# A change to a kernel

A Trainium2 kernel in raw Bass. Each change is traced through the code before it is run; then its result is given, and at the end why.

## The inputs

From the reference program:

~~~python
D_MODEL = 1024
BATCH = 1
SEQ = 1024
DEPTH = 1
ATTN_HEADS = 4
HEAD_DIM = 64
V_DIM = 2 * HEAD_DIM
ATTN_WIDTH = ATTN_HEADS * V_DIM
QK_WIDTH = ATTN_HEADS * 2 * HEAD_DIM
POOL_WINDOWS = (2, 4, 8, 16)
POOL_GROUPS = len(POOL_WINDOWS)
POOL_GROUP_DIM = 128
POOL_WIDTH = POOL_GROUPS * POOL_GROUP_DIM
N_BRANCHES = 2
GATE_WIDTH = N_BRANCHES * D_MODEL
IN_COLS = 2 * QK_WIDTH + ATTN_WIDTH + POOL_WIDTH + GATE_WIDTH
D_FF = 4 * D_MODEL
BLOCK_Q = 128
EPS = 1e-6
NEG_BIG = -1e30
kernel_name = "hybrid_diffattn_pool_gated_block"
_drawn_inputs = setup_inputs
def setup_inputs(seed: int = 0) -> dict:
    key = jax.random.key(seed)
    ks = jax.random.split(key, 20)
    f = jnp.float32
    nrm = lambda k, shape, s: jax.random.normal(k, shape, f) * s
    return {
        "x": jax.random.normal(ks[0], (BATCH, SEQ, D_MODEL), f),
        "norm1_g": 1.0 + nrm(ks[1], (DEPTH, D_MODEL), 0.1),
        "w_in": nrm(ks[2], (DEPTH, D_MODEL, IN_COLS), D_MODEL ** -0.5),
        "b_gate": nrm(ks[3], (DEPTH, GATE_WIDTH), 0.1),
        "q_norm_g": 1.0 + nrm(ks[4], (DEPTH, HEAD_DIM), 0.1),
        "k_norm_g": 1.0 + nrm(ks[5], (DEPTH, HEAD_DIM), 0.1),
        "lam_params": nrm(ks[6], (DEPTH, 4, HEAD_DIM), 0.1),
        "subln_g": 1.0 + nrm(ks[7], (DEPTH, V_DIM), 0.1),
        "pool_w": nrm(ks[8], (DEPTH, POOL_GROUPS, POOL_GROUP_DIM, POOL_GROUP_DIM), POOL_GROUP_DIM ** -0.5),
        "pool_scale": 1.0 + nrm(ks[9], (DEPTH, POOL_WIDTH), 0.1),
        "w_up_attn": nrm(ks[10], (DEPTH, ATTN_WIDTH, D_MODEL), ATTN_WIDTH ** -0.5),
        "w_up_pool": nrm(ks[11], (DEPTH, POOL_WIDTH, D_MODEL), POOL_WIDTH ** -0.5),
        "w_o": nrm(ks[12], (DEPTH, D_MODEL, D_MODEL), D_MODEL ** -0.5),
        "norm2_g": 1.0 + nrm(ks[13], (DEPTH, D_MODEL), 0.1),
        "w_mlp_in": nrm(ks[14], (DEPTH, D_MODEL, D_FF), D_MODEL ** -0.5),
        "w_mlp_out": nrm(ks[15], (DEPTH, D_FF, D_MODEL), D_FF ** -0.5),
    }
def setup_inputs(seed=0):
    import zlib
    import numpy as np
    out = dict(_drawn_inputs(seed))
    spreads = {}
    factors = {}
    for name, (base, spread) in spreads.items():
        noise = np.random.default_rng([zlib.crc32(name.encode()), seed]).standard_normal(out[name].shape)
        drawn = base * np.exp(spread * noise) if base else spread * noise
        out[name] = __import__('jax').numpy.asarray(drawn.astype(out[name].dtype))
    for name, factor in factors.items():
        out[name] = (out[name] * factor).astype(out[name].dtype)
    return out
~~~

## The kernel

This version passes the check below. Parts that the changes do not touch are left out, as marked.

~~~python
from contextlib import ExitStack
import concourse.bass as bass
from concourse import mybir
F32 = mybir.dt.float32
F32R = mybir.dt.float32r
ALU = mybir.AluOpType
ACT = mybir.ActivationFunctionType
AX = mybir.AxisListType
P = 128
KB = 1024
def trunk_layer(nc, x, norm1_g, w_in, b_gate, q_norm_g, k_norm_g, lam_params, subln_g,
                pool_w, pool_scale, w_up_attn, w_up_pool, w_o, norm2_g, w_mlp_in, w_mlp_out, y):
    _, SEQ, D = x.shape
    HEAD = q_norm_g.shape[1]
    VDIM = subln_g.shape[1]
    HEADS = w_up_attn.shape[1] // VDIM
    GROUPS = pool_w.shape[1]
    FF = w_mlp_in.shape[2]
# ... lines 19 to 22 left out
    T = SEQ // P
    KD = D // P
    HT = SEQ // 2
# ... lines 26 to 31 left out
    HALVES = (slice(0, HT), slice(HT, SEQ))
# ... lines 33 to 37 left out
    w_o_v = w_o.rearrange("l (k p) c -> (l p) k c", p=P)
# ... lines 39 to 41 left out
    with ExitStack() as ctx:
        BASE = 1152
        arena_used = []
        def at(name, kb, shape, dt=F32):
            off = BASE + int(kb * KB)
            size = 4
            for n in shape[1:]:
                size *= n
            arena_used.append(off + size)
            return nc.alloc_sbuf_tensor_at(name, shape, dt, offset=off)
        def both(name, kb, shape, apart):
            return (at(name + "_hi", kb, shape, F32R), at(name + "_lo", kb + apart, shape, F32R))
        featT = both("featT", 0, [P, KD, SEQ], 32)
# ... lines 55 to 79 left out
        mergedT = at("mergedT", 128, [P, KD, SEQ])
        gate = at("gate", 208, [P, 2, SEQ])
        ORDER = (4, 0, 5, 1, 6, 2, 7, 3)
        QK, QN = KD // 2, T // 2
        PAIRS = FF // (2 * P)
        QUARTERS = PAIRS // 4
        res = [at(f"res{i}", kb, [P, D]) for i, kb in enumerate((208, 212, 200))]
        g2_row = at("g2_row", 144, [P, D])
        a21_f = at("a21_f", 148, [P, QK, P])
        s1_f = at("s1_f", 150, [P, QK, P])
        h2_row = at("h2_row", 152, [P, D])
        s2_f = at("s2_f", 156, [P, QK, P])
        s34_f = at("s34_f", 158, [P, QK, P])
        comb2 = both("comb2", 64, [P, QK, HT], 8)
        comb3 = both("comb3", 80, [P, QK, HT], 8)
# ... lines 95 to 102 stand in the diff
        acc = at("acc", 0, [P, T, D])
        shared = at("shared", 32, [P, QN, HT])
        s_raw = [at(f"s_raw{i}", kb, [P, 4, HT]) for i, kb in enumerate((160, 40, 48))]
        s_lo = [at(f"s_lo{i}", kb, [P, 4, HT], F32R) for i, kb in enumerate((160, 40, 48))]
        s_hi = [at(f"s_hi{i}", kb, [P, 4, HT], F32R) for i, kb in enumerate((168, 56, 64))]
        o_hi = [at(f"o_hi{i}", kb, [P, 4, HT], F32R) for i, kb in enumerate((176, 72, 80))]
        O_PLACES = ((184, 88, 96, 200), (128, 136, 144, 152))
        o_raw = [[at(f"o_raw{i}_{j}", kb, [P, 4, HT]) for j, kb in enumerate(places)] for i, places in enumerate(O_PLACES)]
# ... lines 111 to 117 left out
        res_store = nc.dram_tensor("res_store", [T, P, D], F32, kind="Internal").ap()
        BLOCK = 1024
# ... lines 120 to 124 left out
        slots = [(slot_hi[:, i], slot_lo[:, i]) for i in range(4)]
# ... lines 126 to 151 left out
        bank = ctx.enter_context(nc.psum_tensor("bank", [P, 8, 512], F32))
        PROJ, TA, TB, OUT = 4, 5, 6, 7
        sems = {}
        def sem(name):
            sems[name] = ctx.enter_context(nc.semaphore(name))
            return sems[name]
# ... lines 158 to 161 left out
        res_out = [sem(f"res_out{i}") for i in range(3)]
        pair_in = [sem(f"pair_in{i}") for i in range(2)]
        u_out = [sem(f"u_out{i}") for i in range(7)]
        acc_in = [sem(f"acc_in{i}") for i in range(2)]
        s_in = [sem(f"s_in{i}") for i in range(3)]
        o_in = [[sem(f"o_in{i}_{j}") for j in range(4)] for i in range(2)]
        vec_in, lam_sem, g1_in, g2_in, y_out = sem("vec_in"), sem("lam_sem"), sem("g1_in"), sem("g2_in"), sem("y_out")
# ... lines 169 to 174 left out
        (proj_full, proj_free, qk_squared, qk_summed, qk_mean, qk_inv, qk_normed, v_hi, v_ready,
         ta_full, ta_hi, ta_free, tb_full, tb_hi, tb_free, score_full, max_ready, exp_ready, recip_ready,
         coef_ready, w_tok_ready, out_full, out_part, out_free, a_squared, a_mean, a_inv, a_scaled,
         a_normed) = (sem(n) for n in (
# ... lines 179 to 182 left out
        masked = sem("masked")
        wide_step = sem("wide_step")
        (pool_step, pooled_ready, pooled_hi, pooled_split, mix_full, mix_hi, mix_split, gate_full, gate_ready,
# ... lines 186 to 192 stand in the diff
             "h2_hi", "h2_f", "h2_lo"))
        t_f, t_hi, t_ready, p_done, first_copied, up_sum, relu_done, u_ready, s_ready = (sem(n) for n in (
            "t_f", "t_hi", "t_ready", "p_done", "first_copied", "up_sum", "relu_done", "u_ready", "s_ready"))
        o_f, d_hi, d_lo, d_tile, d_added, v_moved, folded, y_ready = (sem(n) for n in (
            "o_f", "d_hi", "d_lo", "d_tile", "d_added", "v_moved", "folded", "y_ready"))
        def wait(eng, s, value):
            if not isinstance(value, int) or value > 0:
                eng.wait_ge(s, value)
        def apart(eng):
            eng.sem_inc(passed, 1)
# ... lines 203 to 216 left out
        PIECES = (1, 1, 2)
        POOL_W, WO, MLP0 = 4 * HEADS + 4, 3 * KD + 18, 3 * KD + 26
        def tile_block(d, i):
            return 4 * HEADS + 1 + i if isinstance(d, int) and d == 0 else 3 * d + 18 + i
        GROUP_ORDER = (0, 1, 3, 2)
# ... lines 222 to 232 stand in the diff
            return 8 * (s // 2) + 3 * (s % 2)
        def count_f(s):
            return 4 * (s // 2) + s % 2
        def count_lo(s):
            return 7 * (s // 2) + 2 * (s % 2)
        QUARTER = ((slice(0, QK), slice(0, P)), (slice(0, QK), slice(P, 2 * P)),
# ... lines 239 to 246 stand in the diff
        DOWN = 7 * QUARTERS
        def o_source(n):
# ... lines 249 to 257 left out
        def _(sp):
            def load(r, src, number, parts=8, behind=4, pieces=1):
                wait(sp, w_ready, number - behind)
                if not isinstance(number, int):
                    apart(sp)
                dst, n = k4(raw[r][:], parts), parts // pieces
                for i in range(pieces):
                    sp.dma_start(dst[:, n * i:n * i + n], src[:, n * i:n * i + n]).then_inc(raw_in[r], 16)
# ... lines 266 to 291 left out
            sp.dma_start(lam_in[:].rearrange("p a b -> p (a b)"),
                         lam_params.rearrange("l a b -> l (a b)").to_broadcast([P, 4 * HEAD])).then_inc(lam_sem, 16)
# ... lines 294 to 297 left out
            load(3, w_in_v[:, :, X0 + (GROUPS - 1) * P:X0 + GROUPS * P], 4)
            with sp.Fori(1, HEADS) as h:
                load_head(h)
            load_tile(0, 4)
            sp.wait_ge(w_ready, POOL_W - 4)
# ... lines 303 to 325 stand in the diff
                sp.dma_start(res_store[ORDER[s]], res[s % 3][:]).then_inc(res_out[s % 3], 16)
                if s + 3 < T:
                    sp.wait_ge(h2_ready, s + 1)
                    sp.wait_ge(res_out[s % 3], 16 * (s // 3 + 1))
                    load_res(s + 3)
                if s == 5:
                    sp.wait_ge(h2_ready, s + 1)
                    sp.wait_ge(res_out[2], 32)
                    load_pair(1)
            def store_u(q, p, tile):
                sp.dma_start(u_store[q, p], tile[:]).then_inc(u_out[q], 16)
            def load_s(n):
                c, q = divmod(n, 7)
                sp.wait_ge(u_out[q], 16 * 4 * (c + 1))
                wait(sp, d_tile, 4 * (n - 2))
                sp.dma_start(s_raw[n % 3][:], u_store[q, 4 * c:4 * c + 4].rearrange("q p c -> p q c")).then_inc(s_in[n % 3], 16)
            def load_o(c, b):
                rows = mlp_out_v[:, 8 * c:8 * c + 8, :].rearrange("p (q two) c -> p two q c", two=2)
# ... lines 344 to 377 stand in the diff
                store_u(D3, p, s_tile[3])
            for i in range(7):
                sp.wait_ge(u_out[i], 16 * PAIRS)
            for n in range(2, DOWN):
                c, i = divmod(n, 7)
                if c + 1 < QUARTERS and 2 <= i < 6:
                    wait(sp, d_tile, 28 * c)
                    load_o(c + 1, (3, 1, 0, 2)[i - 2])
# ... lines 386 to 395 left out
        def _(pool):
# ... lines 397 to 464 left out
            with pool.Fori(1, HEADS) as h:
                head(h)
            head(HEADS)
# ... lines 468 to 478 stand in the diff
            for p in range(PAIRS):
                pool.wait_ge(u_ready, 4 * p + 2)
                wait(pool, u_out[1], 16 * p)
                pool.tensor_tensor(s_tile[0][:], u11[:], u21[:], ALU.subtract).then_inc(s_ready, 1)
                pool.wait_ge(u_ready, 4 * p + 3)
                wait(pool, u_out[4], 16 * p)
                pool.tensor_tensor(s_tile[1][:], u21[:], u22[:], ALU.add).then_inc(s_ready, 1)
                pool.wait_ge(s_ready, 4 * p + 2)
                wait(pool, u_out[5], 16 * p)
                pool.tensor_tensor(s_tile[2][:], u11[:], s_tile[1][:], ALU.subtract).then_inc(s_ready, 1)
# ... lines 489 to 492 left out
            def o_sums(c, ks):
                b11, b12, b21, b22 = o_raw[c % 2]
# ... lines 495 to 513 left out
            last = 28 * (QUARTERS - 1)
# ... lines 515 to 525 left out
        def _(act):
            def split_hi(number, r, loads, slot, used=None, used_n=0, width=BLOCK):
                act.wait_ge(raw_in[r], 16 * loads)
                if used is not None:
                    wait(act, used, used_n)
                nc.scalar.activation(slot[0][:, 0:width], raw[r][:, 0:width], ACT.Copy).then_inc(w_hi, 1)
# ... lines 532 to 667 left out
            def next_tile(d, i):
                used = (gate_full, 4 * d + 2 * i + 2) if i < 2 else (up_full, 4 * d + 4)
                split_hi(3 * d + 21 + i, i, PIECES[i] * (HEADS + 2 + d), slots[i], *used)
# ... lines 671 to 699 left out
            with act.Fori(1, KD) as d:
                for g in range(2):
                    gates(d, g, 0)
                    if g == 0:
# ... lines 704 to 745 stand in the diff
                par = p % 2
                src = (pair_f[par][:, P5], pair_f[par][:, P4], b_quarter(p, 0), pair_f[par][:, P6], b_quarter(p, 2),
                       pair_f[par][:, P7], b_quarter(p, 3))[i]
                act.wait_ge(pair_in[par], 16 * (p // 2 + 1))
# ... lines 750 to 773 stand in the diff
                act.wait_ge(up_sum, 7 * p + (3, 5, 6, 7)[i])
                nc.scalar.activation(c[:], c[:], ACT.Relu).then_inc(relu_done, 1)
                act.wait_ge(relu_done, 4 * p + i + 1)
                if p == 0:
                    act.wait_ge(h2_lo, 28)
                else:
                    if i != 1:
                        act.wait_ge(u_out[(D1, None, D4, D2)[i]], 16 * p)
                    act.wait_ge(s_ready, 4 * (p - 1) + (3, 2, 2, 4)[i])
                nc.scalar.activation(u_tile[i][:], c[:], ACT.Square).then_inc(u_ready, 1)
            def down_hi(n):
# ... lines 785 to 808 stand in the diff
                    act.wait_ge(relu_done, 4 * (p - 1) + 1)
                nc.scalar.activation(c11[:], bank[:, product_bank(p, P1), :], ACT.Copy).then_inc(first_copied, 1)
                relu_square(p, 0)
# ... lines 812 to 821 stand in the diff
            def split_lo(number, r, slot, width=BLOCK):
                dve.wait_ge(w_hi, number)
                nc.vector.tensor_tensor(slot[1][:, 0:width], raw[r][:, 0:width], slot[0][:, 0:width],
                                        ALU.subtract).then_inc(w_ready, 1)
# ... lines 826 to 832 left out
            def x_lo(t):
                for b in range(2):
                    dve.wait_ge(xT_hi, 2 * t + b + 1)
                    dst = (slice(None), slice(4 * b, 4 * b + 4), slice(t * P, (t + 1) * P))
# ... lines 837 to 1023 left out
            def next_tile(d, i):
                split_lo(3 * d + 21 + i, i, slots[i])
            def merge(d, br, i, n):
                half = HALVES[i]
                dve.wait_ge(up_full, 4 * d + n + 1)
                dve.wait_ge(gate_ready, 4 * d + 2 * br + i + 1)
                nc.vector.tensor_tensor(gate[:, br, half], gate[:, br, half], bank[:, up_bank(d, 2 * br + i), :],
                                        ALU.mult).then_inc(gated, 1)
                if br == 1:
                    dve.wait_ge(gated, 4 * d + n + 1)
                    nc.vector.tensor_tensor(mergedT[:, bass.ds(d, 1), half], gate[:, 0:1, half],
                                            gate[:, 1:2, half], ALU.add).then_inc(merged_ready, 1)
# ... lines 1036 to 1052 left out
            mix_lo_part(2)
            next_tile(0, 1)
            merge(0, 0, 0, 0)
# ... lines 1056 to 1113 stand in the diff
                dve.wait_ge(r_inv, s + 1)
                dve.wait_ge(res_ready, 2 * s + 2)
# ... lines 1116 to 1139 stand in the diff
                if n % 7 == 0:
                    wait(dve, d_tile, 4 * (n - 6))
                if n == 1:
                    dve.wait_ge(u_ready, 4 * PAIRS)
                if n % 7 == D3 and n > 1:
                    dve.wait_ge(o_f, 4 * (n // 7) + 3)
                if n % 7 == D6:
                    dve.wait_ge(o_f, 4 * (n // 7) + 4)
                nc.vector.tensor_tensor(o_low(n)[:], o_source(n)[:], o_hi[n % 3][:], ALU.subtract).then_inc(d_lo, 1)
# ... lines 1149 to 1177 stand in the diff
                else:
                    down_lo_o(0)
                    down_lo_s(0)
# ... lines 1181 to 1187 stand in the diff
                    dve.wait_ge(relu_done, 4 * (p - 1) + 4)
                    dve.wait_ge(u_ready, 4 * (p - 1) + 4)
                up_add(1, c21, p6, c11)
                dve.wait_ge(up_sum, 7 * p + 1)
# ... lines 1192 to 1216 stand in the diff
                c11_t, c12_t = acc[:, t, HALVES[0]], acc[:, t, HALVES[1]]
                c21_t, c22_t = acc[:, QN + t, HALVES[0]], acc[:, QN + t, HALVES[1]]
# ... lines 1219 to 1221 left out
                if c == 0 and i in (D1, D7):
                    nc.vector.tensor_copy(v if i == D1 else p7, src).then_inc(d_added, 1)
# ... lines 1224 to 1236 left out
                dst = (v, c12_t, p7, v, c21_t, c22_t, c11_t)[i]
                mm = nc.vector.tensor_tensor(dst, dst, src, ALU.add)
# ... lines 1239 to 1249 left out
        def _(pe):
            def passes(out, pairs, start=True, stop=True):
                steps = [(a, b) for (ah, al), (bh, bl) in pairs for a, b in ((ah, bh), (al, bh), (ah, bl))]
                for i, (a, b) in enumerate(steps):
                    mm = nc.tensor.matmul(out, a, b, start=start and i == 0, stop=stop and i == len(steps) - 1)
# ... lines 1255 to 1257 left out
            ALL = slice(None)
# ... lines 1259 to 1418 left out
            def up_projection(d, br, i):
# ... lines 1420 to 1430 left out
                src = (attnT, mixT)[br]
# ... lines 1432 to 1456 left out
            with pe.Fori(1, KD) as d:
                for g in range(2):
                    gates(d, g, 0)
                    gates(d, g, 1)
# ... lines 1461 to 1471 stand in the diff
                for k in range(KD):
# ... lines 1473 to 1515 stand in the diff
                    else:
                        pe.wait_ge(up_sum, 7 * last_p + SUM_FREES[last_i])
# ... lines 1518 to 1527 stand in the diff
                if n == 0:
                    pe.wait_ge(up_sum, 7 * (PAIRS - 1) + SUM_FREES[P5])
                    pe.wait_ge(first_copied, PAIRS)
                if n == 1:
                    pe.wait_ge(up_sum, 7 * PAIRS)
                right = (o_hi[n % 3], o_low(n))
                left = (s_hi[n % 3], s_lo[n % 3])
                for t in range(QN):
                    if n > 1:
                        pe.wait_ge(d_added, 4 * (n - 2) + t + 1)
                    cols = slice(t * P, (t + 1) * P)
# ... lines 1539 to 1558 left out
~~~

## The check

Each version is built for the chip and then run in the instruction-level simulator with its race detector on. The run must end, and the outputs must be finite and agree with the reference within bounds. A version can fail by a data race, a semaphore race, a deadlock, NaN or inf, wrong values, a read of memory that it has not written, or a refusal by the build. The simulator fills memory that was never written with NaN and refuses most reads of bytes that still belong to an earlier tile.

## Change 1, to the kernel above

~~~diff
--- before.py
+++ after.py
@@ -95,8 +95,8 @@
         comb4 = both("comb4", 128, [P, QK, HT], 8)
         pair_raw = [at(f"pair_raw{i}", 192 + 8 * i, [P, KD, 2 * P]) for i in range(2)]
         pair_hi = [at(f"pair_hi{i}", kb, [P, 7, QK, P], F32R) for i, kb in enumerate((160, 96))]
-        pair_lo = [at(f"pair_lo{i}", kb + 14, [P, 7, QK, P], F32R) for i, kb in enumerate((160, 96))]
-        pair_f = [at(f"pair_f{i}", kb + 14, [P, 7, QK, P]) for i, kb in enumerate((160, 96))]
+        pair_lo = [at(f"pair_lo{i}", kb + 16, [P, 7, QK, P], F32R) for i, kb in enumerate((160, 96))]
+        pair_f = [at(f"pair_f{i}", kb + 16, [P, 7, QK, P]) for i, kb in enumerate((160, 96))]
         c11, c21, c22, c12 = (at(f"c{n}", kb, [P, HT]) for n, kb in ((11, 208), (21, 210), (22, 212), (12, 214)))
         u_tile = [at(f"u_tile{i}", 144 + 2 * i, [P, HT]) for i in range(4)]
         s_tile = [at(f"s_tile{i}", 152 + 2 * i, [P, HT]) for i in range(4)]
@@ -186,7 +186,7 @@
          up_full, gated, merged_ready) = (sem(n) for n in (
              "pool_step", "pooled_ready", "pooled_hi", "pooled_split", "mix_full", "mix_hi", "mix_split",
              "gate_full", "gate_ready", "up_full", "gated", "merged_ready"))
-        m_first = sem("m_first")
+        wo_left = sem("wo_left")
         (m_hi, m_split, wo_full, res_ready, r_squared, r_mean, r_inv, h2_ready, h2T_full, h2_hi, h2_f,
          h2_lo) = (sem(n) for n in (
              "m_hi", "m_split", "wo_full", "res_ready", "r_squared", "r_mean", "r_inv", "h2_ready", "h2T_full",
@@ -222,11 +222,11 @@
         def window_of(g):
             return wide_window[g][g % 2] if g in POOL_GROUPS else window[g]
         def gate_bank(d, g, i):
-            return (4, 0, 1, 2)[2 * g + i] if isinstance(d, int) else 2 * g + i
+            return (4, 0, 1, 2)[2 * g + i] if isinstance(d, int) and d == 0 else 2 * g + i
         def mix_bank(n, i):
             return (6 if n % 2 == 0 else 4) + i
         def up_bank(d, n):
-            return (3, 0, 6, 7)[n] if isinstance(d, int) else 4 + n
+            return (3, 0, 6, 7)[n] if isinstance(d, int) and d == 0 else 4 + n
         def k4(ap, n):
             return ap.rearrange("p (k c) -> p k c", k=n)
         def count_hi(s):
@@ -239,8 +239,23 @@
                    (slice(QK, KD), slice(0, P)), (slice(QK, KD), slice(P, 2 * P)))
         def b_quarter(p, q):
             return pair_raw[p % 2][(slice(None),) + QUARTER[q]]
+        WO_SLOT = (0, 1, 3, 2, 4, 5, 6, 7)
+        def wo_leaves(eng, p, i):
+            left = (1, 2, 4, 3)[i // 2] if p == 0 else i // 2 + 1
+            if left == 4:
+                eng.wait_ge(wo_full, 2 * T - 1 + p)
+            else:
+                eng.wait_ge(wo_left, 3 * p + left)
+        def turn(p, i):
+            if p == 0:
+                return i + 1 if i < 2 else i + 3
+            if p == 1:
+                return i + 3 if i < 2 else i + 8
+            return 7 * p + i + 1
+        def h2_bank(s, b):
+            return (5, 4)[b] if s == T - 1 else 4 + 2 * (s % 2) + b
         def product_bank(p, i):
-            return (7 * p + i) % 8
+            return (6, 1, 2, 3, 4, 5, 2)[i] if p == 0 else (7 * p + i) % 8
         P5, P4, P1, P6, P2, P7, P3 = range(7)
         D1, D3, D7, D6, D4, D5, D2 = range(7)
         SUM_FREES = {P5: 6, P4: 5, P6: 1, P2: 3, P7: 4, P3: 7}
@@ -303,23 +318,28 @@
             sp.dma_start(k4(raw[3][:, 0:GROUPS * P], GROUPS), pool_w_v).then_inc(raw_in[3], 16)
             with sp.Fori(1, KD) as d:
                 load_tile(d, 3)
-            for b in range(8):
-                k = 2 * (b % 4)
-                c0 = (b // 4) * 512
-                load(b % 4, w_o_v[:, k:k + 2, c0:c0 + 512], WO + b, parts=2, behind=3 if b < 4 else 4,
-                     pieces=2 if b == 2 else 1)
+            def load_wo(b, r, behind, pieces=1):
+                k, c0 = 2 * (b % 4), (b // 4) * 512
+                load(r, w_o_v[:, k:k + 2, c0:c0 + 512], WO + b, parts=2, behind=behind, pieces=pieces)
             def load_res(s):
                 sp.dma_start(res[s % 3][:], x_rows[ORDER[s]]).then_inc(res_in[s % 3], 16)
             def load_pair(p):
                 sp.dma_start(pair_raw[p % 2][:], mlp_in_v[:, :, 2 * p * P:2 * (p + 1) * P]).then_inc(pair_in[p % 2], 16)
+            load_wo(0, 0, 3)
+            load_wo(1, 1, 3)
+            load_wo(2, 3, 4)
+            load_wo(3, 2, 4, pieces=2)
+            load_wo(4, 0, 4)
+            load_wo(5, 1, 4)
+            load_wo(6, 3, 4)
             sp.wait_ge(merged_ready, 2 * KD)
             load_res(0)
+            load_wo(7, 2, 4)
+            sp.wait_ge(m_split, KD)
+            sp.dma_start(g2_row[:], norm2_g.to_broadcast([P, D])).then_inc(g2_in, 16)
             load_res(1)
             sp.wait_ge(w_ready, WO + 7)
             load_res(2)
-            sp.wait_ge(m_split, T - 1)
-            sp.wait_ge(m_first, 2)
-            sp.dma_start(g2_row[:], norm2_g.to_broadcast([P, D])).then_inc(g2_in, 16)
             load_pair(0)
             for s in range(T):
                 sp.wait_ge(res_ready, 2 * s + 2)
@@ -344,34 +364,35 @@
                 sp.dma_start(o_raw[c % 2][b][:], rows[:, b // 2, :, HALVES[b % 2]]).then_inc(o_in[c % 2][b], 16)
             for p in range(PAIRS):
                 if p + 2 < PAIRS:
-                    sp.wait_ge(t_ready, 7 * (p + 1))
+                    sp.wait_ge(t_ready, turn(p, P3))
                     load_pair(p + 2)
                 if p == PAIRS - 1:
+                    sp.wait_ge(p_done, turn(p, P1))
+                    load_s(1)
+                    sp.wait_ge(p_done, turn(p, P6))
+                    load_o(0, 2)
+                    sp.wait_ge(p_done, turn(p, P2))
+                    load_s(2)
+                sp.wait_ge(u_ready, 4 * p + 1)
+                store_u(D1, p, u_tile[0])
+                if p == PAIRS - 2:
                     sp.wait_ge(t_ready, 7 * PAIRS)
-                    sp.wait_ge(p_done, 7 * (PAIRS - 1))
+                    sp.wait_ge(p_done, turn(p, P3))
                     load_o(0, 0)
                     load_s(0)
                     load_o(0, 3)
-                sp.wait_ge(u_ready, 4 * p + 1)
-                store_u(D1, p, u_tile[0])
+                if p == PAIRS - 1:
+                    sp.wait_ge(p_done, turn(p, P7))
+                    load_o(0, 1)
+                    for i in range(3):
+                        sp.wait_ge(res_out[i], 16 * (3 - i // 2))
+                    for t in range(T):
+                        sp.dma_start(acc[:, t, :], res_store[t]).then_inc(acc_in[t // QN], 16)
                 sp.wait_ge(u_ready, 4 * p + 3)
                 store_u(D4, p, u_tile[2])
                 for i, q in enumerate((D7, D5, D6)):
                     sp.wait_ge(s_ready, 4 * p + 1 + i)
                     store_u(q, p, s_tile[i])
-                if p == PAIRS - 1:
-                    sp.wait_ge(p_done, 7 * p + P7 + 1)
-                    load_o(0, 1)
-                    sp.wait_ge(p_done, 7 * PAIRS)
-                    load_s(1)
-                    load_s(2)
-                    for i in range(3):
-                        sp.wait_ge(res_out[i], 16 * (3 - i // 2))
-                    for t in range(QN):
-                        sp.dma_start(acc[:, t, :], res_store[t]).then_inc(acc_in[0], 16)
-                    load_o(0, 2)
-                    for t in range(QN, T):
-                        sp.dma_start(acc[:, t, :], res_store[t]).then_inc(acc_in[1], 16)
                 sp.wait_ge(u_ready, 4 * p + 4)
                 store_u(D2, p, u_tile[3])
                 sp.wait_ge(s_ready, 4 * p + 4)
@@ -468,11 +489,6 @@
             pool.wait_ge(out_full, T * HEADS)
             wide_sums(3, range(1, 3))
             wide_sums(2, range(3))
-            first_cols = slice(ORDER[0] * P, (ORDER[0] + 1) * P)
-            for i, tiles in enumerate((slice(0, KD - 1), slice(KD - 1, KD))):
-                pool.wait_ge(m_hi, i + 1)
-                pool.tensor_tensor(featT[1][:, tiles, first_cols], mergedT[:, tiles, first_cols],
-                                   featT[0][:, tiles, first_cols], ALU.subtract).then_inc(m_first, 1)
             for s in range(T):
                 x_inverse(s, r_squared, r_mean, r_inv)
             u11, u21, u22, u12 = u_tile
@@ -704,42 +720,37 @@
                         next_tile(d - 1, 2)
                     gates(d, g, 1)
                     next_tile(d, g)
-            def merged_hi(s, tiles=slice(0, KD)):
-                cols = slice(ORDER[s] * P, (ORDER[s] + 1) * P)
-                nc.scalar.activation(featT[0][:, tiles, cols], mergedT[:, tiles, cols], ACT.Copy).then_inc(m_hi, 1)
+            def merged_hi(k):
+                act.wait_ge(merged_ready, 2 * k + 2)
+                nc.scalar.activation(featT[0][:, k, :], mergedT[:, k, :], ACT.Copy).then_inc(m_hi, 1)
+            split_hi(WO + 2, 3, HEADS + 2, slots[WO_SLOT[2]], mix_full, 2 * GROUPS)
             act.wait_ge(gate_full, 4 * KD)
-            act.wait_ge(merged_ready, 2 * (KD - 1))
-            merged_hi(0, slice(0, KD - 1))
-            act.wait_ge(merged_ready, 2 * KD)
-            merged_hi(0, slice(KD - 1, KD))
-            next_tile(KD - 1, 2)
-            split_hi(WO + 3, 3, HEADS + 2, slots[3], mix_full, 2 * GROUPS)
-            act.wait_ge(up_full, 4 * KD)
-            raw_loads = [HEADS + KD + 1, HEADS + KD + 1, PIECES[2] * (HEADS + KD + 1), HEADS + 2]
-            for b in range(4):
-                split_hi(WO + 4 + b, b, raw_loads[b] + 1, slots[4 + b])
-            for s in range(1, T):
-                merged_hi(s)
+            for k in range(KD - 1):
+                merged_hi(k)
+            split_hi(WO + 3, 2, PIECES[2] * (HEADS + KD + 1), slots[WO_SLOT[3]], up_full, 4 * KD)
+            merged_hi(KD - 1)
+            for b, (r, loads) in enumerate(((0, HEADS + KD + 2), (1, HEADS + KD + 2), (3, HEADS + 3),
+                                            (2, PIECES[2] * (HEADS + KD + 1) + 1))):
+                split_hi(WO + 4 + b, r, loads, slots[4 + b])
             def copy_hi(dst, src):
                 return nc.scalar.activation(dst, src, ACT.Copy).then_inc(h2_hi, 1)
             def h2_split_hi(s):
                 t = ORDER[s]
                 cols = slice(t * P, (t + 1) * P)
-                b0, b1 = (k4(bank[:, 4 + 2 * (s % 2) + b, :], 4) for b in range(2))
+                b0, b1 = (k4(bank[:, h2_bank(s, b), :], 4) for b in range(2))
                 f = count_f(s)
                 act.wait_ge(h2T_full, 2 * s + 1)
                 if s % 2 == 0:
-                    wait(act, h2_f, f - 2)
+                    wait(act, h2_f, f - 1)
                     copy_hi(a21_f[:], b0)
-                    act.wait_ge(h2T_full, 2 * s + 2)
-                    copy_hi(featT[0][:, 0:QK, cols], b1)
                     act.wait_ge(h2_f, f + 1)
                     copy_hi(featT[0][:, QK:KD, cols], s1_f[:])
+                    copy_hi(featT[0][:, 0:QK, cols], b1)
                 else:
                     copy_hi(featT[0][:, 0:QK, cols], b0)
                     act.wait_ge(h2T_full, 2 * s + 2)
                     copy_hi(featT[0][:, QK:KD, cols], b1)
-                    for i, (pair, src) in enumerate(((comb3, s34_f), (comb2, s2_f), (comb4, s34_f))):
+                    for i, (pair, src) in enumerate(((comb2, s2_f), (comb3, s34_f), (comb4, s34_f))):
                         act.wait_ge(h2_f, f + 1 + i)
                         copy_hi(pair[0][:, :, cols], src[:])
             def t_split_hi(p, i):
@@ -750,24 +761,28 @@
                 if i in (P5, P6, P4, P7):
                     act.wait_ge(t_f, 4 * p + {P5: 1, P6: 2, P4: 3, P7: 4}[i])
                 if p > 1:
-                    act.wait_ge(p_done, 7 * (p - 2) + i + 1)
+                    act.wait_ge(p_done, turn(p - 2, i))
+                else:
+                    wo_leaves(act, p, i)
                 nc.scalar.activation(pair_hi[par][:, i], src, ACT.Copy).then_inc(t_hi, 1)
             for s in range(T):
                 if s == 0:
-                    act.wait_ge(m_split, T - 1)
-                    act.wait_ge(m_first, 2)
+                    act.wait_ge(m_split, KD)
                 if s == T - 1:
-                    act.wait_ge(wo_full, 2 * T - 1)
-                    t_split_hi(0, 0)
+                    t_split_hi(0, P5)
+                    t_split_hi(0, P4)
                 if s > 0:
                     h2_split_hi(s - 1)
+                if s == T - 1:
+                    t_split_hi(1, P5)
                 act.wait_ge(res_ready, 2 * s + 2)
                 wait(act, r_squared, s)
                 nc.scalar.activation(h2_row[:], res[s % 3][:], ACT.Square, accum_out=x_ss[:, s:s + 1]).then_inc(r_squared, 1)
-            for i in (1, 2, 3):
+            t_split_hi(1, P4)
+            for i in (P1, P6, P2):
                 t_split_hi(0, i)
             h2_split_hi(T - 1)
-            for i in (4, 5, 6):
+            for i in (P7, P3):
                 t_split_hi(0, i)
             def relu_square(p, i):
                 c = (c11, c21, c22, c12)[i]
@@ -785,24 +800,24 @@
                 c, i = divmod(n, 7)
                 wait(act, d_tile, 4 * (n - 2))
                 if n == 1:
-                    act.wait_ge(p_done, 7 * (PAIRS - 1) + P6 + 1)
+                    act.wait_ge(p_done, turn(PAIRS - 1, P6))
                 if i in (D1, D3, D2):
                     act.wait_ge(o_in[c % 2][{D1: 0, D3: 3, D2: 2}[i]], 16 * (c // 2 + 1))
                 else:
                     act.wait_ge(o_f, 4 * c + {D7: 1, D5: 2, D6: 3, D4: 4}[i])
                 nc.scalar.activation(o_hi[n % 3][:], o_source(n)[:], ACT.Copy).then_inc(d_hi, 1)
                 if n == 1:
-                    act.wait_ge(p_done, 7 * PAIRS)
+                    act.wait_ge(p_done, turn(PAIRS - 1, P2))
                 act.wait_ge(s_in[n % 3], 16 * (n // 3 + 1))
                 nc.scalar.activation(s_hi[n % 3][:], s_raw[n % 3][:], ACT.Copy).then_inc(d_hi, 1)
             for p in range(PAIRS):
                 more = p + 1 < PAIRS
                 if more:
-                    for i in range(5):
+                    for i in range(2 if p == 0 else 0, 5):
                         t_split_hi(p + 1, i)
                 else:
                     down_hi(0)
-                act.wait_ge(p_done, 7 * p + P1 + 1)
+                act.wait_ge(p_done, turn(p, P1))
                 if p == 0:
                     act.wait_ge(res_out[0], 48)
                 else:
@@ -812,10 +827,12 @@
                 if more:
                     t_split_hi(p + 1, 5)
                     t_split_hi(p + 1, 6)
+                else:
+                    down_hi(1)
                 relu_square(p, 1)
                 relu_square(p, 2)
                 relu_square(p, 3)
-            for n in range(1, DOWN):
+            for n in range(2, DOWN):
                 down_hi(n)
         @block.vector
         def _(dve):
@@ -1056,58 +1073,74 @@
             merge(0, 0, 1, 1)
             merge(0, 1, 0, 2)
             merge(0, 1, 1, 3)
-            with dve.Fori(1, KD) as d:
+            def tile_weights(d):
                 next_tile(d - 1, 2)
                 next_tile(d, 0)
                 next_tile(d, 1)
+            with dve.Fori(1, KD - 1) as d:
+                tile_weights(d)
                 for i in range(2):
                     merge(d, 0, i, 2 * i)
                     merge(d, 1, i, 2 * i + 1)
-            next_tile(KD - 1, 2)
-            def merged_lo(s):
-                dst = (slice(None), slice(None), slice(ORDER[s] * P, (ORDER[s] + 1) * P))
-                dve.wait_ge(m_hi, s + 2)
-                nc.vector.tensor_tensor(featT[1][dst], mergedT[dst], featT[0][dst], ALU.subtract).then_inc(m_split, 1)
-            split_lo(WO + 3, 3, slots[3])
-            for b in range(4, 8):
-                split_lo(WO + b, b % 4, slots[b])
-            for s in range(1, T):
-                merged_lo(s)
+            def merged_lo(k):
+                dve.wait_ge(m_hi, k + 1)
+                nc.vector.tensor_tensor(featT[1][:, k, :], mergedT[:, k, :], featT[0][:, k, :], ALU.subtract).then_inc(m_split, 1)
+            last = KD - 1
+            tile_weights(last)
+            split_lo(WO + 2, 3, slots[WO_SLOT[2]])
+            merged_lo(0)
+            merged_lo(1)
+            merge(last, 0, 0, 0)
+            merged_lo(2)
+            merged_lo(3)
+            merge(last, 1, 0, 1)
+            merged_lo(4)
+            merged_lo(5)
+            merge(last, 0, 1, 2)
+            merged_lo(6)
+            merge(last, 1, 1, 3)
+            split_lo(WO + 3, 2, slots[WO_SLOT[3]])
+            merged_lo(last)
+            for b, r in enumerate((0, 1, 3, 2)):
+                split_lo(WO + 4 + b, r, slots[4 + b])
             def add_res(s, i):
                 n = 2 * s + i
                 dve.wait_ge(res_in[s % 3], 16 * (s // 3 + 1))
                 dve.wait_ge(wo_full, n + 1)
                 nc.vector.tensor_tensor(res[s % 3][:, HALVES[i]], res[s % 3][:, HALVES[i]], bank[:, n % 4, :],
                                         ALU.add).then_inc(res_ready, 1)
-            def h2_split_lo(s):
+            def h2_parts(s):
                 t = ORDER[s]
-                cols = slice(t * P, (t + 1) * P)
-                b0, b1 = (k4(bank[:, 4 + 2 * (s % 2) + b, :], 4) for b in range(2))
+                return slice(t * P, (t + 1) * P), *(k4(bank[:, h2_bank(s, b), :], 4) for b in range(2))
+            def bottom_sum(s):
+                cols, b0, b1 = h2_parts(s)
+                dve.wait_ge(h2T_full, 2 * s + 2)
+                dve.wait_ge(h2_hi, count_hi(s) + 1)
+                nc.vector.tensor_tensor(s1_f[:], b1, a21_f[:], ALU.add).then_inc(h2_f, 1)
+            def bottom_lo(s):
+                cols, b0, b1 = h2_parts(s)
+                n = count_hi(s)
+                dve.wait_ge(h2_hi, n + 2)
+                nc.vector.tensor_tensor(featT[1][:, QK:KD, cols], s1_f[:], featT[0][:, QK:KD, cols], ALU.subtract).then_inc(h2_lo, 1)
+                dve.wait_ge(h2_hi, n + 3)
+                nc.vector.tensor_tensor(featT[1][:, 0:QK, cols], b1, featT[0][:, 0:QK, cols], ALU.subtract).then_inc(h2_lo, 1)
+            def top_split_lo(s):
+                cols, b0, b1 = h2_parts(s)
                 n, f = count_hi(s), count_f(s)
-                if s % 2 == 0:
-                    dve.wait_ge(h2_hi, n + 2)
-                    nc.vector.tensor_tensor(featT[1][:, 0:QK, cols], b1, featT[0][:, 0:QK, cols], ALU.subtract).then_inc(h2_lo, 1)
-                    nc.vector.tensor_tensor(s1_f[:], b1, a21_f[:], ALU.add).then_inc(h2_f, 1)
-                    dve.wait_ge(h2_hi, n + 3)
-                    nc.vector.tensor_tensor(featT[1][:, QK:KD, cols], s1_f[:], featT[0][:, QK:KD, cols],
-                                            ALU.subtract).then_inc(h2_lo, 1)
-                else:
-                    dve.wait_ge(h2_hi, n + 1)
-                    nc.vector.tensor_tensor(featT[1][:, 0:QK, cols], b0, featT[0][:, 0:QK, cols], ALU.subtract).then_inc(h2_lo, 1)
-                    nc.vector.tensor_tensor(s34_f[:], b0, a21_f[:], ALU.subtract).then_inc(h2_f, 1)
-                    nc.vector.tensor_tensor(s2_f[:], b0, s1_f[:], ALU.subtract).then_inc(h2_f, 1)
-                    dve.wait_ge(h2_hi, n + 2)
-                    nc.vector.tensor_tensor(featT[1][:, QK:KD, cols], b1, featT[0][:, QK:KD, cols],
-                                            ALU.subtract).then_inc(h2_lo, 1)
-                    dve.wait_ge(h2_hi, n + 3)
-                    nc.vector.tensor_tensor(comb3[1][:, :, cols], s34_f[:], comb3[0][:, :, cols], ALU.subtract).then_inc(h2_lo, 1)
-                    dve.wait_ge(h2_f, f + 2)
-                    dve.wait_ge(h2_lo, count_lo(s) + 3)
-                    nc.vector.tensor_tensor(s34_f[:], b1, s2_f[:], ALU.add).then_inc(h2_f, 1)
-                    dve.wait_ge(h2_hi, n + 4)
-                    nc.vector.tensor_tensor(comb2[1][:, :, cols], s2_f[:], comb2[0][:, :, cols], ALU.subtract).then_inc(h2_lo, 1)
-                    dve.wait_ge(h2_hi, n + 5)
-                    nc.vector.tensor_tensor(comb4[1][:, :, cols], s34_f[:], comb4[0][:, :, cols], ALU.subtract).then_inc(h2_lo, 1)
+                dve.wait_ge(h2_hi, n + 1)
+                nc.vector.tensor_tensor(featT[1][:, 0:QK, cols], b0, featT[0][:, 0:QK, cols], ALU.subtract).then_inc(h2_lo, 1)
+                nc.vector.tensor_tensor(s2_f[:], b0, s1_f[:], ALU.subtract).then_inc(h2_f, 1)
+                nc.vector.tensor_tensor(s34_f[:], b0, a21_f[:], ALU.subtract).then_inc(h2_f, 1)
+                dve.wait_ge(h2_hi, n + 3)
+                nc.vector.tensor_tensor(comb2[1][:, :, cols], s2_f[:], comb2[0][:, :, cols], ALU.subtract).then_inc(h2_lo, 1)
+                nc.vector.tensor_tensor(featT[1][:, QK:KD, cols], b1, featT[0][:, QK:KD, cols], ALU.subtract).then_inc(h2_lo, 1)
+                dve.wait_ge(h2_hi, n + 4)
+                nc.vector.tensor_tensor(comb3[1][:, :, cols], s34_f[:], comb3[0][:, :, cols], ALU.subtract).then_inc(h2_lo, 1)
+                dve.wait_ge(h2_f, f + 1)
+                dve.wait_ge(h2_lo, count_lo(s) + 4)
+                nc.vector.tensor_tensor(s34_f[:], b1, s2_f[:], ALU.add).then_inc(h2_f, 1)
+                dve.wait_ge(h2_hi, n + 5)
+                nc.vector.tensor_tensor(comb4[1][:, :, cols], s34_f[:], comb4[0][:, :, cols], ALU.subtract).then_inc(h2_lo, 1)
             def h2_norm(s):
                 if s == 0:
                     dve.wait_ge(g2_in, 16)
@@ -1116,24 +1149,29 @@
                 wait(dve, h2T_full, 2 * s)
                 nc.vector.scalar_tensor_tensor(h2_row[:], res[s % 3][:], x_rstd[:, s:s + 1], g2_row[:],
                                                ALU.mult, ALU.mult).then_inc(h2_ready, 1)
-            def t_sums(p):
+            def t_sum(p, k):
                 par = p % 2
                 b11, b12, b21, b22 = (b_quarter(p, q) for q in range(4))
                 f = pair_f[par]
+                out = (P5, P6, P4, P7)[k]
                 dve.wait_ge(pair_in[par], 16 * (p // 2 + 1))
                 if p > 1:
-                    dve.wait_ge(p_done, 7 * (p - 1))
-                nc.vector.tensor_tensor(f[:, P5], b12, b11, ALU.subtract).then_inc(t_f, 1)
-                dve.wait_ge(t_f, 4 * p + 1)
-                nc.vector.tensor_tensor(f[:, P6], f[:, P5], b22, ALU.subtract).then_inc(t_f, 1)
-                dve.wait_ge(t_f, 4 * p + 2)
-                nc.vector.tensor_tensor(f[:, P4], b21, f[:, P6], ALU.add).then_inc(t_f, 1)
-                nc.vector.tensor_tensor(f[:, P7], b22, b12, ALU.subtract).then_inc(t_f, 1)
+                    dve.wait_ge(p_done, turn(p - 2, P3))
+                else:
+                    wo_leaves(dve, p, out)
+                if k in (1, 2):
+                    dve.wait_ge(t_f, 4 * p + k)
+                a, b, op = ((b12, b11, ALU.subtract), (f[:, P5], b22, ALU.subtract), (b21, f[:, P6], ALU.add),
+                            (b22, b12, ALU.subtract))[k]
+                nc.vector.tensor_tensor(f[:, out], a, b, op).then_inc(t_f, 1)
+            def t_sums(p):
+                for k in range(4):
+                    t_sum(p, k)
             def t_split_lo(p, i):
                 par = p % 2
                 f = pair_f[par]
                 src = (f[:, P5], f[:, P4], b_quarter(p, 0), f[:, P6], b_quarter(p, 2), f[:, P7], b_quarter(p, 3))[i]
-                dve.wait_ge(t_hi, 7 * p + i + 1)
+                dve.wait_ge(t_hi, turn(p, i))
                 nc.vector.tensor_tensor(pair_lo[par][:, i], src, pair_hi[par][:, i], ALU.subtract).then_inc(t_ready, 1)
             def down_lo_o(n):
                 dve.wait_ge(d_hi, 2 * n + 1)
@@ -1149,29 +1187,46 @@
             def down_lo_s(n):
                 dve.wait_ge(d_hi, 2 * n + 2)
                 nc.vector.tensor_tensor(s_lo[n % 3][:], s_raw[n % 3][:], s_hi[n % 3][:], ALU.subtract).then_inc(d_lo, 1)
-            for s in range(T):
+            for s in range(T - 1):
                 add_res(s, 0)
-                if s == T - 1:
-                    t_sums(0)
+                add_res(s, 1)
+                if s == T - 2:
+                    t_sum(0, 0)
+                    t_sum(0, 1)
+                h2_norm(s)
                 if s > 0:
-                    h2_split_lo(s - 1)
-                if s == T - 1:
-                    t_split_lo(0, 0)
-                add_res(s, 1)
-                if s == T - 1:
-                    t_split_lo(0, 1)
-                h2_norm(s)
-            for i in (2, 3):
+                    if s % 2 == 0:
+                        top_split_lo(s - 1)
+                    else:
+                        bottom_sum(s - 1)
+                        bottom_lo(s - 1)
+            t_sum(0, 2)
+            add_res(T - 1, 0)
+            t_sum(0, 3)
+            t_split_lo(0, P5)
+            t_split_lo(0, P4)
+            bottom_sum(T - 2)
+            t_sum(1, 0)
+            bottom_lo(T - 2)
+            t_sum(1, 1)
+            add_res(T - 1, 1)
+            t_sum(1, 2)
+            t_split_lo(1, P5)
+            t_split_lo(1, P4)
+            h2_norm(T - 1)
+            for i in (P1, P6, P2):
                 t_split_lo(0, i)
-            h2_split_lo(T - 1)
-            for i in (4, 5, 6):
+            top_split_lo(T - 1)
+            for i in (P7, P3):
                 t_split_lo(0, i)
             for p in range(PAIRS):
                 more = p + 1 < PAIRS
                 p5, p4, p1, p6, p2, p7, p3 = (bank[:, product_bank(p, i), :] for i in range(7))
-                if more:
-                    if p == 0:
-                        dve.wait_ge(wo_full, 2 * T)
+                if p == 0:
+                    t_sum(1, 3)
+                    for i in range(2, 5):
+                        t_split_lo(1, i)
+                elif more:
                     t_sums(p + 1)
                     for i in range(5):
                         t_split_lo(p + 1, i)
@@ -1181,7 +1236,7 @@
                 def up_add(i, out, psum, other):
                     nc.vector.tensor_tensor(out[:], psum, other[:], ALU.add).then_inc(up_sum, 1)
                 dve.wait_ge(first_copied, p + 1)
-                dve.wait_ge(p_done, 7 * p + P6 + 1)
+                dve.wait_ge(p_done, turn(p, P6))
                 if p == 0:
                     dve.wait_ge(res_out[0], 48)
                 else:
@@ -1192,25 +1247,26 @@
                 if p == 0:
                     dve.wait_ge(res_out[1], 48)
                 up_add(2, c12, p5, c21)
-                dve.wait_ge(p_done, 7 * p + P2 + 1)
+                dve.wait_ge(p_done, turn(p, P2))
                 up_add(3, c11, p2, c11)
                 if more:
                     t_split_lo(p + 1, 5)
                     t_split_lo(p + 1, 6)
-                dve.wait_ge(p_done, 7 * p + P7 + 1)
+                dve.wait_ge(p_done, turn(p, P7))
                 up_add(4, c22, p7, c21)
                 dve.wait_ge(up_sum, 7 * p + 4)
                 up_add(5, c21, p4, c22)
                 dve.wait_ge(up_sum, 7 * p + 5)
                 up_add(6, c22, p5, c22)
-                dve.wait_ge(p_done, 7 * p + P3 + 1)
+                dve.wait_ge(p_done, turn(p, P3))
                 up_add(7, c12, p3, c12)
-            down_lo_o(1)
+            down_lo_s(1)
             dve.wait_ge(o_in[0][1], 16)
+            dve.wait_ge(p_done, 7 * PAIRS)
             nc.vector.tensor_tensor(o_t3[:], o_raw[0][3][:], o_raw[0][1][:], ALU.subtract).then_inc(o_f, 1)
-            down_lo_s(1)
             dve.wait_ge(o_f, 1)
             nc.vector.tensor_tensor(o_raw[0][1][:], o_raw[0][1][:], o_raw[0][0][:], ALU.subtract).then_inc(o_f, 1)
+            down_lo_o(1)
             def down_add(n, t):
                 c, i = divmod(n, 7)
                 src = bank[:, 4 * (n % 2) + t, :]
@@ -1461,11 +1517,9 @@
                 for i in range(2):
                     up_projection(d, 0, i)
                     up_projection(d, 1, i)
-            def out_projection(s, i):
+            def out_projection(s, i, after=None):
                 n = 2 * s + i
                 cols = slice(ORDER[s] * P, (ORDER[s] + 1) * P)
-                if i == 0:
-                    wait(pe, m_split, s)
                 if s == 0:
                     pe.wait_ge(gate_ready, 4 * KD)
                 wait(pe, res_ready, n - 3)
@@ -1473,43 +1527,55 @@
                     if s == 0:
                         if k % 2 == 0:
                             pe.wait_ge(w_ready, WO + 4 * i + k // 2)
-                        pe.wait_ge(m_first, 1 + (k == KD - 1))
-                    w = (k4(slots[4 * i + k // 2][0], 2), k4(slots[4 * i + k // 2][1], 2))
+                        pe.wait_ge(m_split, k + 1)
+                    slot = slots[WO_SLOT[4 * i + k // 2]]
+                    w = (k4(slot[0], 2), k4(slot[1], 2))
                     mm = passes(bank[:, n % 4, :], [(cut(featT, ALL, k, cols), cut(w, ALL, k % 2))],
                                 start=k == 0, stop=k == KD - 1)
+                    if s == T - 1 and k in (1, 3, 5):
+                        mm.then_inc(wo_left, 1)
+                    if k == after:
+                        h2_transpose(s - 1)
                 mm.then_inc(wo_full, 1)
             def h2_transpose(s):
                 pe.wait_ge(h2_ready, s + 1)
                 if s < 2:
                     pe.wait_ge(gated, 4 * KD)
+                elif s == T - 1:
+                    pe.wait_ge(h2_lo, count_lo(s - 1) + 2)
+                elif s % 2 == 0:
+                    pe.wait_ge(h2_lo, count_lo(s - 2) + 2)
                 else:
-                    pe.wait_ge(h2_f, count_f(s - 2) + (1 if s % 2 == 0 else 3))
+                    pe.wait_ge(h2_f, count_f(s - 2) + 3)
                 for b in range(2):
                     for k in range(4):
                         kk = 4 * b + k
-                        mm = nc.tensor.transpose(bank[:, 4 + 2 * (s % 2) + b, k * P:(k + 1) * P],
+                        mm = nc.tensor.transpose(bank[:, h2_bank(s, b), k * P:(k + 1) * P],
                                                  h2_row[:, kk * P:(kk + 1) * P], ident[:])
                     mm.then_inc(h2T_full, 1)
             for s in range(T):
                 out_projection(s, 0)
-                if s > 0:
-                    h2_transpose(s - 1)
-                out_projection(s, 1)
+                out_projection(s, 1, None if s == 0 else 0 if s == T - 1 else 3)
             LO, HI = slice(0, HT), slice(HT, SEQ)
             K1, K2 = slice(0, QK), slice(QK, KD)
             LEFT = (cut(featT, ALL, K2, HI), cut(featT, ALL, K1, HI), cut(featT, ALL, K1, LO), comb2,
                     cut(featT, ALL, K2, LO), comb3, comb4)
-            LEFT_READY = (23, 23, 24, 27, 25, 26, 28)
+            LEFT_READY = (22, 23, 24, 25, 26, 27, 28)
             def product(p, i):
                 m = 7 * p + i
                 if p == 0:
                     pe.wait_ge(h2_lo, LEFT_READY[i])
-                pe.wait_ge(t_ready, m + 1)
-                if m < 4:
-                    pe.wait_ge(res_ready, 2 * T - 3 + m)
-                elif m < 8:
-                    pe.wait_ge(h2_f, 16)
-                else:
+                pe.wait_ge(t_ready, turn(p, i))
+                if p == 0:
+                    if i in (P4, P1, P6):
+                        pe.wait_ge(res_ready, {P4: 2 * T - 2, P1: 2 * T - 1, P6: 2 * T}[i])
+                    elif i == P2:
+                        pe.wait_ge(h2_f, 16)
+                    elif i == P3:
+                        pe.wait_ge(first_copied, 1)
+                elif p == 1 and i == P6:
+                    pe.wait_ge(up_sum, 7)
+                elif m > 8:
                     last_p, last_i = divmod(m - 8, 7)
                     if last_i == P1:
                         pe.wait_ge(first_copied, last_p + 1)
@@ -1518,10 +1584,13 @@
                 right = (pair_hi[p % 2][:, i], pair_lo[p % 2][:, i])
                 passes(bank[:, product_bank(p, i), :],
                        [(cut(right, ALL, k), (LEFT[i][0][:, k, :], LEFT[i][1][:, k, :])) for k in range(QK)]).then_inc(p_done, 1)
+            product(0, P5)
+            product(0, P4)
+            product(1, P5)
+            h2_transpose(T - 1)
+            product(1, P4)
             for p in range(PAIRS):
-                for i in range(7):
-                    if p == 0 and i == 2:
-                        h2_transpose(T - 1)
+                for i in range(0 if p > 1 else 2, 7):
                     product(p, i)
             def down_product(n):
                 pe.wait_ge(d_lo, 2 * n + 2)
~~~

### Trace

1. The diff, hunk by hunk.
- `pair_lo`/`pair_f` move from +14 to +16 KiB.
- Semaphore `m_first` goes and `wo_left` arrives.
- `gate_bank`/`up_bank` use the special banks only for int `d == 0`.
- New `WO_SLOT`, `wo_leaves`, `turn`, `h2_bank`; `product_bank` for p = 0 becomes a table.
- SP: w_o loads permuted over raws 0, 1, 3, 2; `g2_row` waits `m_split`; final loads reordered.
- Pool: the two `m_first` subtractions go.
- ACT: `merged_hi` per k; new order in `h2_split_hi`; `t_split_hi` and `down_hi(1)` moved.
- DVE: `merged_lo` per k; `h2_split_lo` becomes `bottom_sum`, `bottom_lo`, `top_split_lo`; the `for s` loop is reordered.
- PE: `out_projection` takes `after`; new waits for transposes and products; products of pairs 0 and 1 interleave.

2. Addresses. `[P, 7, QK, P]` is 7·4·128·4 = 14 KiB. `pair_hi0` spans 160–174 and `pair_lo0` 176–190; pair 1 spans 96–110 and 112–126, below `comb4` at 128. No overlap among the printed neighbours. `slot_hi`/`slot_lo` offsets are left out.

3. Do the w_o loads and splits still agree? `WO` = 3·8+18 = 42. Load 0 (raw 0) waits 39 = `tile_block(7, 0)`. Load 3 (raw 2) waits 41 = `tile_block(7, 2)`. Loads 4 to 7 wait 42 to 45, the previous users of raws 0, 1, 3, 2. The ACT counts fit: raw 2 is given `PIECES[2] * (HEADS + KD + 1)` with `pieces=2`, then one more increment. Blocks 0 and 1 are `next_tile(7, 0)` and `next_tile(7, 1)`, numbers 42 and 43. These agree.

4. Does the merge tail hang? ACT's `merged_hi(0..6)` need `merged_ready` up to 14, given by DVE's loop through d = 6. DVE's `merged_lo(0)` to `(6)` then proceed, the last merges raise `merged_ready` to 16, and ACT, after `split_hi(WO + 3)` with `up_full` 32, does `merged_hi(7)`. DVE's `split_lo(WO + 3)` needs `w_hi` 45, which ACT gives before that. SP's wait on `m_split` 8 comes after `load_wo(7)` is issued. No cycle here, and `g2_row` (144–148, inside `mergedT`) is written only after every subtraction has read it.

5. Do the `turn` numbers match the queues? ACT, DVE and PE all use order 0P5, 0P4, 1P5, 1P4, then pair 0's P1..P3, then pair 1's. `turn` gives 1, 2, 3, 4, 5–9, 10–14, then 15 for (2, P5). They match. Banks: pair 0's P1 and P3 share bank 2, with P3 behind `first_copied` 1; (1, P6) in bank 2 waits `up_sum` 7; (1, P1) in bank 1 waits `up_sum` 5, the release of P4. These close.

6. The counts inside the h2 split. Even s gives 3 `h2_hi`, 1 `h2_f`, 2 `h2_lo`; odd s gives 5, 3, 5. With s = 7: `count_f` = 13 and `count_lo` = 23, ending at 16 and 28, as `LEFT_READY` and P2's wait expect. The `comb` order (comb2, K2, comb3, comb4) matches 25, 26, 27, 28. `bottom_sum` reads b1 before ACT's copy of b1, which waits `h2_f`, so the bank is not shared at once.

7. The s loop across engines, by hand.
DVE, s = 0: `add_res(0, 0)`, `add_res(0, 1)`, `h2_norm(0)`; no split. ACT, s = 0: waits `m_split` 8 and `res_ready` 2, then Square, `r_squared` = 1. Pool's `x_inverse(0, r_squared, r_mean, r_inv)` gives `r_inv` 1. `h2_norm(0)` finishes, `h2_ready` = 1.
PE: `out_projection(1, 0)`, then `out_projection(1, 1, 3)`, which after k = 3 issues `h2_transpose(0)`; `gated` 32 and `h2_ready` 1 hold, so `h2T_full` reaches 2 and `wo_full` 4.
DVE, s = 1: the two `add_res` pass, `res_ready` = 4. Next comes `h2_norm(1)`, whose line is `dve.wait_ge(r_inv, s + 1)`, so it needs `r_inv` ≥ 2. Only after it come `bottom_sum(0)` and `bottom_lo(0)`.
ACT, s = 1: first `h2_split_hi(0)`. It waits `h2T_full` 1, copies `a21_f` (`h2_hi` = 1), then executes `act.wait_ge(h2_f, f + 1)` with `count_f(0)` = 0, so it needs `h2_f` ≥ 1. The Square that raises `r_squared` to 2 is after this call.

8. Can anything else raise `h2_f` to 1? Its printed increments are in `bottom_sum` and `top_split_lo`, both on DVE and both after `h2_norm(1)`. Can `r_inv` reach 2 without the Square for s = 1? `x_inverse` is left out, but it takes `r_squared` and makes the reciprocal used as `x_rstd[:, s:s + 1]`; its source `x_ss[:, s:s + 1]` is written by that Square's `accum_out`. A Pool instruction yielding it earlier would read the statistic before that Square has written it, so the second `r_inv` depends on the second Square.
Does a queue let a later instruction overtake? The Trainium skill's page on PSUM says the ScalarE, VectorE and GpSimdE queues are strict FIFO, so neither Square nor `bottom_sum` can pass the blocked wait.

9. The cycle is therefore: ACT waits `h2_f` 1 from DVE's `bottom_sum(0)`; DVE stands before it in `h2_norm(1)`, waiting `r_inv` 2; Pool waits `r_squared` 2; ACT's Square stands behind its own wait. Before the change `h2_split_lo(s - 1)` came ahead of `h2_norm(s)` on DVE, which broke this ring. The reorder puts the norm first while ACT still splits first, and the even branch's wait also precedes its copy of b1.

10. Remaining places. `wo_left` is raised six times at s = 7, as `wo_leaves` expects (1–3 for half 0, 4–6 for half 1). The tail loads are reached only after this loop. Nothing there comes before the halt at s = 1.

11. Forecast: the earlier phases close, and the first certain failure is the four-way wait at s = 1, met on every schedule because each wait needs a semaphore raised only behind another blocked wait. The simulator should stop with ACT on `h2_f`, DVE on `r_inv`, Pool on `r_squared`, and PE and SP idle behind them. The unseen body of `x_inverse` is the only reservation.

Verdict before the run: it deadlocks (chance of passing: 4 in 100).

### Result

The version deadlocked.

~~~text
DeadlockException: Deadlock detected!
simulate(): machine quiescent with 7 timeline(s) still parked — deadlock:
  Core 0: ACT waits for DVE, DVE waits for PL, PL waits for ACT.
  The program has branches, so an instruction said to be still to come may never run.
  Core 0: ACT is stuck at I-2510 (Activation, kernel.py:736): h2_f (Sem213) is 0 and must be >= 1. DVE I-4569 (TensorTensor, kernel.py:1119) would add 1, but comes 3 instructions after I-4565, where DVE is stuck; 15 more instructions would add to it.
  Core 0: DVE is stuck at I-4565 (EventSemaphore, just before kernel.py:1150): r_inv (Sem209) is 1 and must be >= 2. PL I-1214 (TensorTensor, kernel.py:432) would add 1, but comes 2 instructions after I-1211, where PL is stuck; 6 more instructions would add to it.
  Core 0: PL is stuck at I-1211 (EventSemaphore, just before kernel.py:430): r_squared (Sem207) is 1 and must be >= 2. ACT I-2514 (Activation, kernel.py:780) would add 1, but comes 3 instructions after I-2510, where ACT is stuck; 6 more instructions would add to it.
  Core 0: PE is stuck at I-7867 (EventSemaphore, just before kernel.py:1553): h2_ready (Sem210) is 1 and must be >= 2. DVE I-4566 (TensorScalarPtr, kernel.py:1150) would add 1, but comes 1 instruction after I-4565, where DVE is stuck; 6 more instructions would add to it.
  Core 0: SP is stuck at I-349 (EventSemaphore, just before kernel.py:325): h2_ready (Sem210) is 1 and must be >= 2. DVE I-4566 (TensorScalarPtr, kernel.py:1150) would add 1, but comes 1 instruction after I-4565, where DVE is stuck; 6 more instructions would add to it.
~~~

## Trying a fix

Steps 7 to 9 found this ring. The message's h2_f is 0 and needs 1 on ACT, r_inv is 1 and needs 2 on DVE, and r_squared is 1 and needs 2 on Pool. The odd splits hide the same ring: `top_split_lo(1)` also stands behind `h2_norm(2)`. Both kinds of sum must precede the norm; `bottom_lo` need not.

~~~diff
--- before.py
+++ after.py
@@ -1194,11 +1194,11 @@
                     t_sum(0, 0)
                     t_sum(0, 1)
+                if s % 2 == 1:
+                    bottom_sum(s - 1)
+                elif s > 0:
+                    top_split_lo(s - 1)
                 h2_norm(s)
-                if s > 0:
-                    if s % 2 == 0:
-                        top_split_lo(s - 1)
-                    else:
-                        bottom_sum(s - 1)
-                        bottom_lo(s - 1)
+                if s % 2 == 1:
+                    bottom_lo(s - 1)
             t_sum(0, 2)
             add_res(T - 1, 0)
~~~

ACT's `h2_split_hi(s - 1)` now gets every `h2_f` it waits for before DVE asks for `r_inv` s + 1, so the Square follows. The order of increments within `h2_f` and `h2_lo` is unchanged, so `count_f`, `count_lo` and the transposes' waits still fit. The tail already sums before `h2_norm(T - 1)`. The risk is a second fault in the slot reuse or the closing loads, whose addresses are partly left out. Chance of passing: 77 in 100.

The patched version passed the check.

The run confirms that the ring is gone at s = 1 and on the later trips; the patched version was not run on a chip. The patch cures the fault: the needed sums now come first. It gives up the norm's place ahead of `bottom_sum` and of all of `top_split_lo`. "Both kinds of sum must precede the norm" is too strong: the Square ahead of `h2_split_hi(s - 1)` on ACT would also open the ring at s = 1. That Square writes `h2_row`, which `h2_transpose(s - 1)` reads, but its own wait for `res_ready` 2 * s + 2 already covers that transpose.

## Why change 1 failed

The rule comes from the code and the message: no wait may need an increment queued behind another wait of the same ring. Before the change, `h2_split_lo(s - 1)` ahead of `h2_norm(s)` protected these lines.

A chip would hang as well (not run): each wait is a semaphore in program order, and the Trainium skill's PSUM page calls the ScalarE, VectorE and GpSimdE queues strict FIFO.

The trace in hindsight. The forecast was right. Step 7 found both blocked waits, and steps 8 and 9 closed the ring.

Step 11, "the four-way wait at s = 1", is false: the ring has three members, ACT, DVE and Pool, which step 9 lists correctly. Step 2, "No overlap among the printed neighbours", is false: `s_raw0` at 160–168 lies in `pair_hi0` (160–174), and `o_hi0` at 176–184 in `pair_lo0` (176–190); these are reuses later in time, and the patched version passed with them.

Step 8's dependence of `r_inv` on the second Square rested on the left-out body of `x_inverse`; the message confirms it.

To carry over. When work is reordered inside a loop shared by several engines, write each engine's order for s = 1, for an even and an odd s, and for the special last trips, and check that no wait needs an increment that sits behind another wait of the same ring.
